# A change to a kernel

A Trainium2 kernel in Tile for eight cores. Each change is traced through the code before it is run; then its result is given, and at the end why.

## The inputs

From the reference program:

~~~python
D_MODEL = 1024
BATCH = 1
SEQ = 2048
DEPTH = 1
HEAD_DIM = 64
A_HEADS = 6
A_WIDTH = A_HEADS * HEAD_DIM
DILATED_PATTERNS = ((128, 1), (512, 4), (2048, 16))
B_HEADS = 6
B_NOPE = 64
B_ROPE = 32
B_VDIM = 64
Q_RANK = 192
KV_RANK = 128
B_WIDTH = B_HEADS * B_VDIM
ROPE_THETA = 10000.0
QBLOCK = 128
C_GROUPS = 4
C_GROUP_DIM = 64
C_WIDTH = C_GROUPS * C_GROUP_DIM
CHUNK = 128
MIX_WIDTH = A_WIDTH + B_WIDTH + C_WIDTH
D_FF = 4 * D_MODEL
ALPHA = (2 * DEPTH) ** 0.25
BETA = (8 * DEPTH) ** -0.25
EPS = 1e-5
NEG_INF = -1e30
OFF_CQ = 3 * A_WIDTH
OFF_CKV = OFF_CQ + Q_RANK
OFF_KPE = OFF_CKV + KV_RANK
OFF_U = OFF_KPE + B_ROPE
OFF_V = OFF_U + C_WIDTH
P_IN = OFF_V + C_WIDTH
kernel_name = 'hybrid_dilated_mla_sgu_deepnorm_encoder'
_first_inputs = setup_float32
_narrow_inputs = setup_float32
~~~

The reference program's inputs, by name, type and shape, before any split over the cores:

~~~text
x: bfloat16 [1, 2048, 1024]
w_in: bfloat16 [1, 1024, 2016]
q_norm: bfloat16 [1, 192]
w_q_up: bfloat16 [1, 192, 576]
kv_norm: bfloat16 [1, 128]
w_kv_up: bfloat16 [1, 128, 768]
sgu_ln_g: bfloat16 [1, 256]
sgu_ln_b: bfloat16 [1, 256]
sgu_w: bfloat16 [1, 4, 128, 128]
sgu_b: bfloat16 [1, 4, 128]
mix_norm: bfloat16 [1, 1024]
w_out: bfloat16 [1, 1024, 1024]
ln1_g: bfloat16 [1, 1024]
ln1_b: bfloat16 [1, 1024]
w_ff1: bfloat16 [1, 1024, 4096]
b_ff1: bfloat16 [1, 4096]
w_ff2: bfloat16 [1, 4096, 1024]
b_ff2: bfloat16 [1, 1024]
ln2_g: bfloat16 [1, 1024]
ln2_b: bfloat16 [1, 1024]
~~~

## The kernel

This version passes the check below.

~~~python
import numpy as np
import ml_dtypes
from concourse import bass, mybir
import concourse.libnrt as libnrt
from concourse.kernels.custom_comms.operand import get_peer_info
AF = mybir.ActivationFunctionType
ALU = mybir.AluOpType
AX = mybir.AxisListType
BF = mybir.dt.bfloat16
F32 = mybir.dt.float32
ds = bass.ds
S, D, DFF = 2048, 1024, 4096
NC, TL = 8, 256
ALPHA = 2.0 ** 0.25
EPS = 1e-5
QS = 96.0 ** -0.5
SLOPES = [float(np.float32(2.0 ** (-8.0 * k / 6))) for k in range(1, 7)]
INVALID = 1e30
ONES = float(np.array([0x3F803F80], np.uint32).view(np.float32)[0])
SHIFT = 64.0
DEN_MAX = 1e33
TALL = 270.0
def input_shard_spec():
    return {"x": (None, ("core_a", "core_b", "hbm"), None)}
def _rope_table():
    inv = 10000.0 ** (-np.arange(0, 32, 2, dtype=np.float32) / np.float32(32))
    ang = np.arange(S, dtype=np.float32)[:, None] * inv[None, :].astype(np.float32)
    c, s = np.cos(ang), np.sin(ang)
    k = np.concatenate([c, c, -s, s], axis=1)
    return np.concatenate([k, k * QS], axis=1).astype(np.float32)
def _dist_table():
    out = np.full((NC, 2, 128, 832), INVALID, np.float32)
    pi = np.arange(128)
    hf, cc, mm = pi // 64, (pi % 64) // 16, pi % 16
    for c in range(NC):
        for e in range(2):
            i = 16 * mm + 4 * cc + 2 * hf + e
            kj = np.arange(384)
            off = kj[None] - 64 - i[:, None]
            kpos = TL * c - 64 + kj
            ok = (np.abs(off) <= 64) & ((kpos >= 0) & (kpos < S))[None]
            out[c, e, :, 0:384] = np.where(ok, np.abs(off), INVALID)
            l = np.arange(128)
            lq = 16 * c + mm
            off = l[None] - lq[:, None]
            for a in range(2):
                ok = (np.abs(off) <= 64) & ((cc % 2) == a)[:, None]
                out[c, e, :, 384 + 128 * a:512 + 128 * a] = np.where(ok, 16 * np.abs(off), INVALID)
            kj = np.arange(192)
            n = 4 * mm + cc
            off = kj[None] - 64 - n[:, None]
            kp = 64 * c - 64 + kj
            ok = (np.abs(off) <= 64) & ((kp >= 0) & (kp < 512))[None]
            out[c, e, :, 640:832] = np.where(ok, 4 * np.abs(off), INVALID)
    return out.astype(ml_dtypes.bfloat16)
def kernel(tc, ins, outs):
    nc = tc.nc
    G = [list(range(NC))]
    x, w_in = ins["x"][0], ins["w_in"][0]
    w_q_up, w_kv_up = ins["w_q_up"][0], ins["w_kv_up"][0]
    sgu_w, w_out = ins["sgu_w"][0], ins["w_out"][0]
    w_ff1, w_ff2 = ins["w_ff1"][0], ins["w_ff2"][0]
    out = outs[0][0]
    ident_d = nc.inline_tensor(np.eye(128).astype(ml_dtypes.bfloat16), name="ident_tab")
    rope_d = nc.inline_tensor(_rope_table(), name="rope_tab")
    dist_d = nc.inline_tensor(_dist_table(), name="dist_tab")
    qsc = np.zeros((128, 3), np.float32)
    for p in range(3):
        qsc[:64, p] = 0.125 / SLOPES[2 * p]
        qsc[64:, p] = 0.125 / SLOPES[2 * p + 1]
    qsc_d = nc.inline_tensor(qsc, name="qscale_tab")
    vall = nc.dram_tensor("v_all", [10 * TL, 384], BF)
    pid = nc.sync.partition_id()
    const = tc.alloc_tile_pool(name="const", bufs=1)
    ps = tc.alloc_tile_pool(name="ps", bufs=1, space=bass.MemoryType.PSUM)
    wk = tc.alloc_tile_pool(name="wk", bufs=2)
    mem = tc.alloc_tile_pool(name="mem", bufs=1)
    def at(off, shape, name, dt=BF, bufs=1):
        return mem.tile(list(shape), dt, name=name, tag=name, offset=off, bufs=bufs)
    def tps(shape):
        return ps.tile(list(shape), BF, name="tps", tag="tps", bufs=1)
    def one(shape=(128, 512), dt=F32):
        return ps.tile(list(shape), dt, name="one", tag="one", bufs=4)
    def acc(shape, tag):
        return ps.tile(list(shape), F32, name=tag, tag=tag, bufs=2 if tag == "acc_m" else 1)
    K = tc.keep_in_program_order
    hold = [None]
    def sdma(out, in_):
        d = K(nc.sync.dma_start(out=out, in_=in_))
        if hold[0] is not None:
            tc.add_manual_dep(d.ins, hold[0].ins.name, mybir.DependencyInfo(mybir.DependencyClass.Sync, mybir.DependencyReason.DATA), reason="issue later")
            hold[0] = None
        return d
    def adma(out, in_):
        return K(nc.scalar.dma_start(out=out, in_=in_))
    def brow(t, key, n, dma=sdma):
        dma(t, ins[key][0:1, :].to_broadcast([128, n]))
    w_in_v = w_in.rearrange("(k p) f -> p k f", p=128)
    ident = const.tile([128, 128], BF, name="ident")
    adma(ident[:], ident_d[:, :])
    x_sb = at(130816, [128, 2, D], "x_sb", BF)
    for qt in range(2):
        sdma(x_sb[:, qt, :], x[qt * 128:(qt + 1) * 128, :])
    w_c = at(97536, [128, 8, 352], "w_c", BF)
    sdma(w_c[:, 0:4, :], w_in_v[:, 0:4, 1152:1504])
    sdma(w_c[:, 4:8, :], w_in_v[:, 4:8, 1152:1504])
    rope = const.tile([128, 2, 128], F32, name="rope")
    sdma(rope[:], rope_d[ds(pid * TL, TL), :].rearrange("(j p) f -> p j f", p=128))
    gn = const.tile([128, 320], BF, name="gn")
    brow(gn[:, 192:320], "kv_norm", 128)
    brow(gn[:, 0:192], "q_norm", 192)
    wkvu = at(181760, [128, 768], "wkvu", BF)
    sdma(wkvu[:], w_kv_up)
    w_kv_in = at(167168, [128, 8, 768], "w_kv_in", BF)
    for k in range(0, 8, 4):
        sdma(w_kv_in[:, k:k + 4, :], w_in_v[:, k:k + 4, 384:1152])
    wqu = at(179456, [96, 2, 576], "wqu", BF)
    sdma(wqu[:], w_q_up.rearrange("(k p) f -> p k f", p=96))
    kT = at(0, [128, 8, 6, TL], "kT", BF)
    w_uv = at(103168, [128, 8, 512], "w_uv", BF)
    sg_g = const.tile([128, 256], BF, name="sg_g")
    sg_b = const.tile([128, 256], BF, name="sg_b")
    rows = const.tile([60, 128], BF, name="rows")
    qscale = const.tile([128, 3], F32, name="qscale")
    w_qa = at(83968, [128, 8, 384], "w_qa", BF)
    sguw = at(142336, [128, 4, 128], "sguw")
    dist = at(139008, [128, 2, 832], "dist", BF)
    kall = at(43264, [128, 10, 768], "kall", BF)
    sdma(qscale[:], qsc_d[:, :])
    def late_loads(after):
        hold[0] = after
        sdma(w_qa[:], w_in_v[:, :, 0:384])
        for r0 in (0, 9):
            sdma(vall[r0 * TL:(r0 + 1) * TL, :].rearrange("(p a) f -> p (a f)", a=2), kall[:, r0, :])
        sdma(dist[:], dist_d[ds(pid, 1)].rearrange("o e p f -> p (o e) f"))
    def sgu_loads():
        sdma(rows[0:32, :], ins["b_ff1"][0].rearrange("(a b) -> a b", b=128))
        sdma(rows[32:36, :], ins["sgu_b"][0])
        for i, key in enumerate(("mix_norm", "ln1_g", "ln1_b")):
            sdma(rows[36 + 8 * i:44 + 8 * i, :], ins[key][0].rearrange("(a b) -> a b", b=128))
        sdma(sguw[:], sgu_w.rearrange("g t s -> t g s"))
        brow(sg_g[:], "sgu_ln_g", 256, sdma)
        brow(sg_b[:], "sgu_ln_b", 256, sdma)
    qT = at(126208, [128, 6, TL], "qT", BF)
    warm = const.tile([128, 512], BF, name="warm")
    nc.vector.memset(warm[:].bitcast(F32), 0.0)
    kT_ones = kT[96:128].rearrange("p r h i -> p (r h i)").bitcast(F32)
    nc.gpsimd.memset(kT_ones[:, 0:3072], ONES)
    nc.vector.memset(kT_ones[:, 3072:6144], ONES)
    nc.vector.memset(qT[96:128].rearrange("p h i -> p (h i)").bitcast(F32), 0.0)
    for r0 in (0, 9):
        nc.vector.memset(kall[:, r0, :].bitcast(F32), 0.0)
    half = const.tile([128, 8], F32, name="half")
    nc.gpsimd.memset(half[:], -0.5)
    kT1 = const.tile([128, 1], BF, name="ones_col")
    nc.gpsimd.memset(kT1[:], 1.0)
    vb = at(24576, [128, 16, 6, 65], "vb", BF)
    v65 = at(121088, [128, 2, 6, 65], "v65")
    nc.gpsimd.memset(v65[:, :, :, 64:65], 1.0)
    wk_k = at(159232, [128, 384], "wk_k")
    nc.vector.tensor_copy(wk_k[:].rearrange("p (h d) -> p h d", h=6), wkvu[:].rearrange("p (h v d) -> p v h d", v=2, d=64)[:, 0])
    wv_v = wkvu[:].rearrange("p (h v d) -> p v h d", v=2, d=64)[:, 1]
    def rsqrt(dst, src, scale, n, eps=EPS, dve=False):
        t = wk.tile([128, 8], F32, name="rs_t", tag="rs_t", bufs=4)
        if dve:
            nc.vector.tensor_scalar(out=t[:, 0:n], in0=src, scalar1=scale, scalar2=eps, op0=ALU.mult, op1=ALU.add)
        else:
            K(nc.gpsimd.tensor_scalar(out=t[:, 0:n], in0=src, scalar1=scale, scalar2=eps, op0=ALU.mult, op1=ALU.add))
        K(nc.gpsimd.tensor_tensor(out=dst, in0=t[:, 0:n], in1=half[:, 0:n], op=ALU.pow))
    A2 = ALPHA * ALPHA
    def mm(out, lhsT, rhs, start, stop):
        K(nc.tensor.matmul(out, lhsT=lhsT, rhs=rhs, start=start, stop=stop))
    def tr_(out, in_):
        K(nc.tensor.transpose(out, in_, ident[:]))
    def keep_warm(n, tag):
        p = acc((128, 512), tag)
        for i in range(n):
            mm(p[:], warm[:, 0:128], warm[:], True, True)
    keep_warm(7, "acc_d")
    xT = at(113920, [128, 8, TL], "xT", BF)
    for qt in range(2):
        for i in range(2):
            p = one((128, 4, 128), BF)
            for k in range(4):
                tr_(p[:, k, :], x_sb[:, qt, (4 * i + k) * 128:(4 * i + k + 1) * 128])
            (nc.scalar.copy if i else nc.vector.tensor_copy)(xT[:, 4 * i:4 * i + 4, qt * 128:(qt + 1) * 128], p[:])
    cqT = at(150784, [96, 4, TL], "cqT")
    ckv_own = at(152832, [128, TL], "ckv_own")
    kown = at(118016, [96, 6, TL], "kown")
    ss = const.tile([128, 2, 2], F32, name="ss")
    rs = const.tile([128, 2, 2], F32, name="rs")
    cps, cns = [], []
    for qt in range(2):
        tok = slice(qt * 128, (qt + 1) * 128)
        p = one()
        cps.append(p)
        for k in range(8):
            mm(p[:, 0:352], xT[:, k, tok], w_c[:, k, :], k == 0, k == 7)
        junk = wk.tile([128, 384], F32, name="junk", tag="junk", bufs=1)
        nc.scalar.activation(junk[:, 0:128], p[:, 192:320], AF.Square, scale=128.0 ** -0.5, accum_out=ss[:, qt, 0:1])
        rsqrt(rs[:, qt, 0:1], ss[:, qt, 0:1], 1.0, 1)
        cn = at(153856 + qt * 1088, [128, 544], f"cn{qt}")
        cns.append(cn)
        ra = wk.tile([128, 32], F32, name="ra", tag="ra")
        rb = wk.tile([128, 32], F32, name="rb", tag="rb")
        nc.vector.tensor_mul(ra[:], p[:, 320:352], rope[:, qt, 0:32])
        nc.vector.tensor_mul(rb[:, 0:16], p[:, 336:352], rope[:, qt, 32:48])
        nc.vector.tensor_mul(rb[:, 16:32], p[:, 320:336], rope[:, qt, 48:64])
        nc.vector.tensor_add(cn[:, 320:352], ra[:], rb[:])
        nc.vector.scalar_tensor_tensor(out=cn[:, 192:320], in0=p[:, 192:320], scalar=rs[:, qt, 0:1], in1=gn[:, 192:320], op0=ALU.mult, op1=ALU.mult)
    keep_warm(4, "acc_m")
    t = tps((32, 2, 128))
    t2 = ps.tile([128, 2, 128], BF, name="acc_d", tag="acc_d", bufs=1)
    for qt in range(2):
        tr_(t[:, qt, :], cns[qt][:, 320:352])
    nc.scalar.copy(kown[64:96, 0, :], t[:].rearrange("p q t -> p (q t)"))
    for qt in range(2):
        tr_(t2[:, qt, :], cns[qt][:, 192:320])
    nc.vector.tensor_copy(ckv_own[:], t2[:].rearrange("p q t -> p (q t)"))
    keep_warm(2, "acc_m")
    nc.vector.tensor_copy(kown[64:96, 1:6, :], kown[64:96, 0:1, :].to_broadcast([32, 5, TL]))
    for pr in range(3):
        p = one((64, 2, TL)) if pr == 0 else acc((64, 2, TL), "acc_m")
        for i in range(2):
            h = 2 * pr + i
            mm(p[:, i, :], wk_k[:, h * 64:(h + 1) * 64], ckv_own[:], True, True)
        kc = (nc.vector.tensor_copy if pr == 1 else nc.scalar.copy)(kown[0:64, 2 * pr:2 * pr + 2, :], p[:])
        if pr == 1:
            hold[0] = kc
    sdma(w_uv[:], w_in_v[:, :, 1504:2016])
    for qt in range(2):
        p = one() if qt else acc((128, 512), "acc_d")
        mm(p[:, 0:384], ckv_own[:, qt * 128:(qt + 1) * 128], wv_v, True, True)
        (nc.scalar.copy if qt else nc.vector.tensor_copy)(v65[:, qt, :, 0:64], p[:, 0:384].rearrange("p (h d) -> p h d", h=6))
    for qt in range(2):
        cn, p = cns[qt], cps[qt]
        junk = wk.tile([128, 384], F32, name="junk", tag="junk", bufs=1)
        nc.scalar.activation(junk[:, 128:320], p[:, 0:192], AF.Square, scale=192.0 ** -0.5, accum_out=ss[:, qt, 1:2])
        rsqrt(rs[:, qt, 1:2], ss[:, qt, 1:2], 1.0, 1)
        cf = wk.tile([128, 192], F32, name="cf", tag="cf", bufs=1)
        nc.vector.scalar_tensor_tensor(out=cf[:], in0=p[:, 0:192], scalar=rs[:, qt, 1:2], in1=gn[:, 0:192], op0=ALU.mult, op1=ALU.mult)
        nc.vector.tensor_copy(cn[:, 0:192], cf[:])
        nc.vector.tensor_sub(cn[:, 352:544], cf[:], cn[:, 0:192])
    zs = [at(160000 + qt * 2048, [128, 512], f"z{qt}", F32) for qt in range(2)]
    def z_proj(qt):
        p = one()
        for k in range(8):
            mm(p[:], xT[:, k, qt * 128:(qt + 1) * 128], w_uv[:, k, :], k == 0, k == 7)
        nc.scalar.activation(zs[qt][:], p[:], AF.Gelu_apprx_tanh)
    qa = at(129280, [128, 3, 2, 128], "qa", BF)
    def q_a(pr):
        p = one()
        for k in range(8):
            mm(p[:, 0:TL], w_qa[:, k, pr * 128:(pr + 1) * 128], xT[:, k, :], k == 0, k == 7)
        pv = p[:, 0:TL].rearrange("p (mm cc hf e) -> p e hf cc mm", cc=4, hf=2, e=2)
        for e in range(2):
            nc.scalar.mul(qa[:, pr, e, :].rearrange("p (hf cc mm) -> p hf cc mm", hf=2, cc=4), pv[:, e], qscale[:, pr:pr + 1])
    def q_in(qt):
        t = tps((128, 4, 128))
        for i, c0 in enumerate((0, 96, 352, 448)):
            tr_(t[0:96, i, :], cns[qt][:, c0:c0 + 96])
        nc.vector.tensor_copy(cqT[:, :, qt * 128:(qt + 1) * 128], t[0:96])
    qbs = {}
    def q_up(qt):
        tok = slice(qt * 128, (qt + 1) * 128)
        bs = [one(), acc((128, 512), "acc_m" if qt else "acc_d")]
        for g in range(2):
            for k in range(4):
                mm(bs[g][:, 0:288], cqT[:, k, tok], wqu[:, k % 2, g * 288:(g + 1) * 288], k == 0, k == 3)
        qb = at(156032, [128, 2, 3, 96], "qb", bufs=2)
        ra = at(158464, [128, 2, 3, 32], "qra", F32)
        rb = at(159232, [128, 2, 3, 32], "qrb", F32)
        def tab(lo, n):
            return rope[:, qt, lo:lo + n].unsqueeze(1).to_broadcast([128, 3, n])
        for g in range(2):
            bv = bs[g][:, 0:288].rearrange("p (h d) -> p h d", h=3)
            nc.scalar.mul(qb[:, g, :, 0:64], bv[:, :, 0:64], QS)
            nc.vector.tensor_mul(ra[:, g], bv[:, :, 64:96], tab(64, 32))
            nc.vector.tensor_mul(rb[:, g, :, 0:16], bv[:, :, 80:96], tab(96, 16))
            nc.vector.tensor_mul(rb[:, g, :, 16:32], bv[:, :, 64:80], tab(112, 16))
        nc.vector.tensor_add(qb[:, :, :, 64:96], ra[:], rb[:])
        qbs[qt] = qb
    def q_out(qt):
        t = tps((96, 6, 128))
        for h in range(6):
            tr_(t[:, h, :], qbs[qt][:, h // 3, h % 3, :])
        nc.vector.tensor_copy(qT[0:96, :, qt * 128:(qt + 1) * 128], t[:])
    kT_own = at(147712, [128, 768], "kT_own", BF)
    kps = [one(), acc((128, 512), "acc_m"), acc((128, 512), "acc_d")]
    for pr in range(3):
        for k in range(8):
            mm(kps[pr][:, 0:TL], w_kv_in[:, k, pr * 128:(pr + 1) * 128], xT[:, k, :], k == 0, k == 7)
        nc.scalar.copy(kT_own[:, pr * TL:(pr + 1) * TL], kps[pr][:, 0:TL])
    q_in(0)
    q_in(1)
    v_own = at(149248, [128, 2, 384], "v_own", BF)
    for qt in range(2):
        p = one()
        for k in range(8):
            mm(p[:, 0:384], xT[:, k, qt * 128:(qt + 1) * 128], w_kv_in[:, k, 384:768], k == 0, k == 7)
        vc = nc.vector.tensor_copy(v_own[:, qt, :], p[:, 0:384])
        if qt == 0:
            q_up(0)
            q_up(1)
    q_out(0)
    q_out(1)
    late_loads(vc)
    vdst = vall[TL:9 * TL, :]
    with tc.collective(replica_groups=G, shared_outs=[kT[0:96], vb[:], kall[:, 1:9, :], vdst], sems=4) as cc:
        i0 = cc.remote_dma_broadcast_einops(kT[0:96].rearrange("p r h i -> p r (h i)"), kown[:].rearrange("p h i -> p (h i)"), remote_sem=cc.sems[0], repeat="R p f -> S p R f")
        i1 = cc.remote_dma_broadcast_einops(vb[:].rearrange("p (r j) h d -> p r (j h d)", r=8), v65[:].rearrange("p j h d -> p (j h d)"), remote_sem=cc.sems[1], repeat="R p f -> S p R f")
        i2 = cc.remote_dma_broadcast_einops(kall[:, 1:9, :], kT_own[:], remote_sem=cc.sems[2], repeat="R p f -> S p R f")
        i3 = cc.remote_dma_broadcast_einops(vdst.rearrange("(r j p) f -> r j p f", r=8, j=2), v_own[:], remote_sem=cc.sems[3], repeat="R p j f -> S R j p f")
        cc.wait_inc(cc.sems[0], i0, acquire=[kT[0:96]])
        cc.wait_inc(cc.sems[1], i1, acquire=[vb[:]])
        cc.wait_inc(cc.sems[2], i2, acquire=[kall[:, 1:9, :]])
        cc.wait_inc(cc.sems[3], i3, acquire=[vdst])
    kwin = at(58624, [128, 3, 768], "kwin", BF)
    for pr in range(3):
        sdma(kwin[:, pr, :].rearrange("p (r i) -> p r i", r=3), kall[:, ds(pid, 3), pr * TL:(pr + 1) * TL])
    V1 = at(63232, [128, 3, 384], "V1", BF)
    sdma(V1[:], vall[ds(pid * TL + 192, 384), :].rearrange("(j p) f -> p j f", p=128))
    V4 = at(65536, [128, 2, 4, 384], "V4", BF)
    sdma(V4[:, 0], vall[ds(pid * TL, 512), :].rearrange("(p r) f -> p r f", r=4))
    sdma(V4[0:64, 1], vall[ds(pid * TL + 512, 256), :].rearrange("(p r) f -> p r f", r=4))
    V16 = at(71680, [128, 16, 384], "V16", BF)
    sdma(V16[:], vdst.rearrange("(l r) f -> l r f", r=16))
    sgu_loads()
    y_c = const.tile([128, 2, 256], BF, name="y_c")
    ssy = const.tile([128, 6], F32, name="ssy")
    rsy = const.tile([128, 6], F32, name="rsy")
    pcol = const.tile([128, 60], F32, name="pcol")
    wsT = at(143360, [128, 4, 128], "wsT")
    w1, w2 = [], []
    w1v = w_ff1.rearrange("(k p) f -> p k f", p=128)
    w2v = w_ff2.rearrange("(k p) f -> p k f", p=128)
    def load_w1(n, off):
        t = at(off, [128, 8, 1024], f"w1_{n}")
        w1.append(t)
        for k in range(0, 8, 4):
            sdma(t[:, k:k + 4, :], w1v[:, k:k + 4, n * 1024:(n + 1) * 1024])
    def load_w2(n, off):
        t = at(off, [128, 8, D], f"w2_{n}")
        w2.append(t)
        for k in range(0, 8, 4):
            sdma(t[:, k:k + 4, :], w2v[:, n * 8 + k:n * 8 + k + 4, :])
    yT = at(134912, [128, 8, TL], "yT", BF)
    def put(src, qt, kk0, nk, eng=0):
        t = ps.tile([128, nk, 128], BF, name="acc_d", tag="acc_d", bufs=1) if eng else tps((128, nk, 128))
        for k in range(nk):
            tr_(t[:, k, :], src[:, k * 128:(k + 1) * 128])
        for k in range(nk):
            dst, m = yT[:, kk0 + k, qt * 128:(qt + 1) * 128], pcol[:, 36 + kk0 + k:37 + kk0 + k]
            if eng:
                nc.scalar.mul(dst, t[:, k, :], m)
            else:
                nc.vector.tensor_scalar_mul(dst, t[:, k, :], m)
    def sgu():
        p = tps((128, 4, 128))
        for g in range(4):
            tr_(p[:, g, :], sguw[:, g, :])
        nc.scalar.copy(wsT[:], p[:])
        yield
        p = one((128, 60), BF)
        K(nc.tensor.transpose(p[:], rows[:], ident[0:60, 0:60]))
        nc.vector.tensor_copy(pcol[:], p[:])
        vns = []
        for qt in range(2):
            z = zs[qt]
            st = wk.tile([128, 6], F32, name="st", tag="st")
            mv = wk.tile([128, 2], F32, name="mv", tag="mv")
            rv = wk.tile([128, 1], F32, name="rv", tag="rv")
            nc.vector.bn_stats(out=st[:], in_=z[:, 256:512])
            nc.vector.bn_aggr(out=mv[:], in_=st[:])
            rsqrt(rv[:], mv[:, 1:2], 1.0, 1, EPS, True)
            vn = wk.tile([128, 256], BF, name="vn", tag="vn", bufs=2)
            nc.vector.tensor_scalar(out=vn[:], in0=z[:, 256:512], scalar1=mv[:, 0:1], scalar2=rv[:], op0=ALU.subtract, op1=ALU.mult)
            K(nc.gpsimd.tensor_mul(vn[:], vn[:], sg_g[:]))
            K(nc.gpsimd.tensor_add(vn[:], vn[:], sg_b[:]))
            vns.append(vn)
            yield
        for _ in range(6):
            yield
        for qt in range(2):
            z, vn = zs[qt], vns[qt]
            p = one()
            for g in range(4):
                mm(p[:, g * 64:(g + 1) * 64], wsT[:, g, :], vn[:, g * 64:(g + 1) * 64], True, True)
            for g in range(4):
                c = slice(g * 64, (g + 1) * 64)
                nc.vector.scalar_tensor_tensor(out=z[:, c], in0=p[:, c], scalar=pcol[:, 32 + g:33 + g], in1=z[:, c], op0=ALU.add, op1=ALU.mult)
            junk = wk.tile([128, 384], F32, name="junk", tag="junk", bufs=1)
            nc.scalar.activation(junk[:, 0:256], z[:, 0:256], AF.Square, scale=1.0 / 16, accum_out=ssy[:, qt:qt + 1])
            rsqrt(rsy[:, qt:qt + 1], ssy[:, qt:qt + 1], A2, 1, EPS * A2)
            yield
            yield
        for qt in range(2):
            nc.scalar.mul(y_c[:, qt, :], zs[qt][:, 0:256], rsy[:, qt:qt + 1])
            yield
        for _ in range(4):
            yield
        for qt in range(2):
            put(y_c[:, qt, :], qt, 6, 2)
            yield
    def shift(h):
        nm = wk.tile([128, 2], BF, name="nm", tag="nm")
        for qt in range(2):
            b = one((128, 2, TL))
            (mm if h < 2 else nc.tensor.matmul)(b[:], lhsT=qT[:, h, qt * 128:(qt + 1) * 128], rhs=kT[:, 0:8:4, h, :], start=True, stop=True)
            nc.vector.tensor_reduce(out=nm[:, qt:qt + 1], in_=b[:], axis=AX.XY, op=ALU.max, negate=True)
        yield
        p = one()
        for qt in range(2):
            (mm if h < 2 else nc.tensor.matmul)(p[96:97, qt * 128:(qt + 1) * 128], lhsT=nm[:, qt:qt + 1], rhs=ident[:], start=True, stop=True)
        lo = wk.tile([97, 2], F32, name="lo", tag="lo")
        nc.vector.tensor_reduce(out=lo[96:97, 0:1], in_=p[96:97, 0:TL], axis=AX.X, op=ALU.min)
        nc.vector.tensor_scalar(out=lo[96:97, 1:2], in0=lo[96:97, 0:1], scalar1=TALL, scalar2=0.0, op0=ALU.add, op1=ALU.min)
        nc.vector.tensor_scalar(out=lo[96:97, 0:1], in0=lo[96:97, 1:2], scalar1=1000.0, scalar2=-SHIFT, op0=ALU.mult, op1=ALU.add)
        nc.vector.tensor_scalar_add(qT[96:97, h, :], p[96:97, 0:TL], lo[96:97, 0:1])
        yield
    yfb = const.tile([128, 2, 6, 64], F32, name="yfb")
    ssb = const.tile([128, 4], F32, name="ssb")
    rda = const.tile([128, 6, 2], F32, name="rda")
    def pass2(h):
        o = acc((128, 2, 65), "acc_m")
        prev = None
        def pv(pe, c):
            for i in range(2):
                for qt in range(2):
                    nc.tensor.matmul(o[:, qt, :], lhsT=pe[:, i, qt * 128:(qt + 1) * 128], rhs=vb[:, c + i, h, :], start=(c + i == 0 and qt == 0), stop=(c + i == 15), skip_group_check=True)
        pend = []
        for c in range(0, 16, 2):
            s = one()
            for i in range(2):
                (mm if h < 3 else nc.tensor.matmul)(s[:, i * TL:(i + 1) * TL], lhsT=kT[:, c // 2, h, i * 128:(i + 1) * 128], rhs=qT[:, h, :], start=True, stop=True)
            pe = at(37056, [128, 2, TL], "pe", BF, bufs=6)
            nc.scalar.activation(pe[:], s[:].rearrange("p (c q) -> p c q", c=2), AF.Exp)
            pend.append((pe, c))
            if len(pend) > 2:
                pv(*pend.pop(0))
            yield
        for a in pend:
            pv(*a)
            yield
        rd = rda[:, h, :].unsqueeze(2)
        nc.vector.tensor_scalar_max(rd, o[:, :, 64:65], 1e-35)
        nc.vector.reciprocal(rd, rd)
        nc.vector.tensor_mul(yfb[:, :, h, :], o[:, :, 0:64], rd.to_broadcast([128, 2, 64]))
        if h == 4:
            for qt in range(2):
                junk = wk.tile([128, 384], F32, name="junk", tag="junk", bufs=1)
                nc.scalar.activation(junk[:, 0:320], yfb[:, qt, 0:5, :].rearrange("p h d -> p (h d)"), AF.Square, scale=384.0 ** -0.5, accum_out=ssb[:, qt:qt + 1])
        if h == 5:
            for qt in range(2):
                junk2 = wk.tile([128, 64], F32, name="junk2", tag="junk2")
                nc.vector.tensor_tensor_reduce(out=junk2[:], in0=yfb[:, qt, 5, :], in1=yfb[:, qt, 5, :], op0=ALU.mult, op1=ALU.add, scale=1.0 / 384, scalar=ssb[:, qt:qt + 1], accum_out=ssb[:, 2 + qt:3 + qt])
            rsqrt(rsy[:, 2:4], ssb[:, 2:4], A2, 2, EPS * A2, True)
    unsafe = [None]
    def check():
        mn = wk.tile([128, 4], F32, name="mn", tag="mn", bufs=1)
        ok = wk.tile([128, 2], BF, name="ok", tag="ok", bufs=1)
        nc.vector.tensor_reduce(out=mn[:, 0:1], in_=rda[:].rearrange("p h q -> p (h q)"), axis=AX.X, op=ALU.min)
        nc.vector.tensor_reduce(out=mn[:, 1:2], in_=rda[:].rearrange("p h q -> p (h q)"), axis=AX.X, op=ALU.max)
        nc.vector.tensor_scalar(out=mn[:, 0:1], in0=mn[:, 0:1], scalar1=1.0 / DEN_MAX, scalar2=1.0, op0=ALU.is_ge, op1=ALU.mult)
        nc.vector.tensor_scalar(out=mn[:, 1:2], in0=mn[:, 1:2], scalar1=DEN_MAX, scalar2=mn[:, 0:1], op0=ALU.is_le, op1=ALU.mult)
        nc.vector.tensor_scalar(out=mn[:, 2:4], in0=ssb[:, 2:4], scalar1=3.0e38, scalar2=mn[:, 1:2], op0=ALU.is_le, op1=ALU.mult)
        nc.vector.tensor_mul(ok[:, 0:1], mn[:, 2:3], mn[:, 3:4])
        p = acc((128, 2, 65), "acc_m").rearrange("p a b -> p (a b)")
        nc.tensor.matmul(p[0:1, 0:1], lhsT=ok[:, 0:1], rhs=kT1[:, 0:1], start=True, stop=True)
        cnt = const.tile([1, 1], mybir.dt.int32, name="cnt")
        nc.vector.tensor_copy(cnt[:], p[0:1, 0:1])
        unsafe[0] = cnt
    def exact():
        banks = ("acc_d", "tps")
        def bank(i):
            return ps.tile([128, 512], F32, name=banks[i % 2], tag=banks[i % 2], bufs=1)
        with tc.For_i(0, 6, 1) as h:
            hs = ds(h, 1)
            nm = wk.tile([128, 2], BF, name="nm1", tag="nm1")
            for qt in range(2):
                pm = wk.tile([128, 4], F32, name="pm", tag="pm")
                for j in range(4):
                    b = bank(j)
                    nc.tensor.matmul(b[:], lhsT=qT[0:96, hs, qt * 128:(qt + 1) * 128], rhs=kT[0:96, 2 * j:2 * j + 2, hs, :], start=True, stop=True)
                    nc.vector.tensor_reduce(out=pm[:, j:j + 1], in_=b[:], axis=AX.X, op=ALU.max)
                nc.vector.tensor_reduce(out=nm[:, qt:qt + 1], in_=pm[:], axis=AX.X, op=ALU.max, negate=True)
            p = bank(0)
            for qt in range(2):
                nc.tensor.matmul(p[96:97, qt * 128:(qt + 1) * 128], lhsT=nm[:, qt:qt + 1], rhs=ident[:], start=True, stop=True)
            nc.vector.tensor_copy(qT[96:97, hs, :], p[96:97, 0:TL].unsqueeze(1))
            o = acc((128, 2, 65), "acc_m")
            for c in range(0, 16, 2):
                s = bank(c // 2 + 1)
                for i in range(2):
                    nc.tensor.matmul(s[:, i * TL:(i + 1) * TL], lhsT=kT[:, c // 2, hs, i * 128:(i + 1) * 128], rhs=qT[:, hs, :], start=True, stop=True)
                pe = at(37056, [128, 2, TL], "pe", BF, bufs=6)
                nc.scalar.activation(pe[:], s[:].rearrange("p (c q) -> p c q", c=2), AF.Exp)
                for i in range(2):
                    for qt in range(2):
                        nc.tensor.matmul(o[:, qt, :], lhsT=pe[:, i, qt * 128:(qt + 1) * 128], rhs=vb[:, c + i, hs, :], start=(c + i == 0 and qt == 0), stop=(c + i == 15), skip_group_check=True)
            r = wk.tile([128, 2, 1], F32, name="rdx", tag="rdx")
            nc.vector.reciprocal(r[:], o[:, :, 64:65])
            nc.vector.tensor_mul(yfb[:, :, hs, :], o[:, :, 0:64].unsqueeze(2), r[:].unsqueeze(2).to_broadcast([128, 2, 1, 64]))
        for qt in range(2):
            junk = wk.tile([128, 384], F32, name="junk", tag="junk", bufs=1)
            nc.scalar.activation(junk[:, 0:384], yfb[:, qt].rearrange("p h d -> p (h d)"), AF.Square, scale=384.0 ** -0.5, accum_out=ssb[:, 2 + qt:3 + qt])
        rsqrt(rsy[:, 2:4], ssb[:, 2:4], A2, 2, EPS * A2, True)
    def dil():
        units = [(e, pr, hh) for e in range(2) for pr in range(3) for hh in range(2)]
        accs, dens = {}, {}
        Pt = [[at(o + 1792 * i, [128, 896], f"P{i}{hh}") for hh, o in enumerate((90624, 118016))] for i in range(2)]
        for a in Pt:
            for P in a:
                nc.vector.memset(P[:, 832:896].bitcast(F32), 0.0)
        def score(e, pr):
            if pr == 0:
                accs[e] = acc((128, 6, 64), "acc_d")
                dens[e] = wk.tile([128, 6, 1], F32, name="den", tag="den", bufs=2)
            Ts, m0, Ps = [], [], []
            qs = [qa[64 * hh:64 * hh + 64, pr, e, :] for hh in range(2)]
            s1 = [one(), one()]
            for hh in range(2):
                (mm if e + pr == 0 else nc.tensor.matmul)(s1[hh][:, 0:384], lhsT=qs[hh], rhs=kwin[64 * hh:64 * hh + 64, pr, 192:576], start=True, stop=True)
            for hh in range(2):
                T = at(83968, [128, 832], "T", F32, bufs=2)
                mx0 = wk.tile([128, 1], F32, name="mx0", tag="mx0", bufs=4)
                nc.vector.tensor_tensor_reduce(out=T[:, 0:384], in0=s1[hh][:, 0:384], in1=dist[:, e, 0:384], op0=ALU.subtract, op1=ALU.max, scale=1.0, scalar=-3.0e38, accum_out=mx0[:])
                Ts.append(T)
                m0.append(mx0)
            yield
            s2 = [one(), one()]
            k16 = [kall[64 * hh:64 * hh + 64, 1:9, pr * TL:(pr + 1) * TL].rearrange("p r (i c) -> p c r i", c=16) for hh in range(2)]
            k4 = [kwin[64 * hh:64 * hh + 64, pr, :].rearrange("p (n r) -> p r n", r=4) for hh in range(2)]
            for a in range(2):
                for hh in range(2):
                    for g in range(4):
                        r0 = e + 2 * (g // 2) + 8 * (g % 2)
                        nc.tensor.matmul(s2[hh][32 * g:32 * g + 32, 128 * a:128 + 128 * a], lhsT=qs[hh][:, 32 * g:32 * g + 32], rhs=k16[hh][:, r0 + 4 * a], start=True, stop=True)
            for hh in range(2):
                for hf in range(2):
                    nc.tensor.matmul(s2[hh][64 * hf:64 * hf + 64, 256:448], lhsT=qs[hh][:, 64 * hf:64 * hf + 64], rhs=k4[hh][:, e + 2 * hf], start=True, stop=True)
            for hh in range(2):
                h, T = 2 * pr + hh, Ts[hh]
                mx = wk.tile([128, 1], F32, name="mx", tag="mx", bufs=4)
                nmx = wk.tile([128, 1], F32, name="nmx", tag="nmx", bufs=4)
                nc.vector.tensor_tensor_reduce(out=T[:, 384:832], in0=s2[hh][:, 0:448], in1=dist[:, e, 384:832], op0=ALU.subtract, op1=ALU.max, scale=1.0, scalar=m0[hh][:], accum_out=mx[:])
                nc.vector.tensor_scalar_mul(nmx[:], mx[:], -SLOPES[h])
                P = Pt[(3 * e + pr) % 2][hh]
                nc.scalar.activation(P[:, 0:832], T[:], AF.Exp, scale=SLOPES[h], bias=nmx[:], accum_out=dens[e][:, h, :])
                Ps.append(P)
            yield
            return Ps
        def tr(P, u):
            t = tps((128, 7, 128))
            for j in range(7):
                nc.tensor.transpose(t[:, j, :], P[:, j * 128:(j + 1) * 128], ident[:])
            PT = at(122624, [128, 7, 128], "PT", BF, bufs=2)
            nc.vector.tensor_copy(PT[:], t[:])
            return PT
        def pv(e, pr, hh, PT):
            o, h = accs[e], 2 * pr + hh
            hc = slice(h * 64, (h + 1) * 64)
            for j in range(3):
                nc.tensor.matmul(o[:, h, :], lhsT=PT[:, j, :], rhs=V1[:, j, hc], start=(h == 0 and j == 0), stop=False, skip_group_check=True)
            for g in range(4):
                r0 = e + 2 * (g // 2) + 8 * (g % 2)
                gs = slice(32 * g, 32 * g + 32)
                for a in range(2):
                    nc.tensor.matmul(o[gs, h, :], lhsT=PT[:, 3 + a, gs], rhs=V16[:, r0 + 4 * a, hc], start=False, stop=False, skip_group_check=True)
            for hf in range(2):
                hs = slice(64 * hf, 64 * hf + 64)
                nc.tensor.matmul(o[hs, h, :], lhsT=PT[:, 5, hs], rhs=V4[:, 0, e + 2 * hf, hc], start=False, stop=False, skip_group_check=True)
                nc.tensor.matmul(o[hs, h, :], lhsT=PT[0:64, 6, hs], rhs=V4[0:64, 1, e + 2 * hf, hc], start=False, stop=(hf == 1), skip_group_check=True)
        def fin(e):
            rd = wk.tile([128, 6, 1], F32, name="rd", tag="rd")
            nc.vector.reciprocal(rd[:], dens[e][:])
            yf = wk.tile([128, 6, 64], F32, name="yf", tag="yf", bufs=1)
            nc.vector.tensor_mul(yf[:], accs[e][:], rd[:].to_broadcast([128, 6, 64]))
            junk = wk.tile([128, 384], F32, name="junk", tag="junk", bufs=1)
            nc.scalar.activation(junk[:, 0:384], yf[:].rearrange("p h d -> p (h d)"), AF.Square, scale=384.0 ** -0.5, accum_out=ssy[:, 4 + e:5 + e])
            rsqrt(rsy[:, 4 + e:5 + e], ssy[:, 4 + e:5 + e], A2, 1, EPS * A2)
            yield
            ya = wk.tile([128, 384], BF, name="ya", tag="ya", bufs=1)
            nc.vector.tensor_scalar_mul(ya[:], yf[:].rearrange("p h d -> p (h d)"), rsy[:, 4 + e:5 + e])
            yield
            if e:
                yield "pause"
            t = tps((128, 3, 128))
            for k in range(3):
                (tr_ if e else lambda o, i: nc.tensor.transpose(o, i, ident[:]))(t[:, k, :], ya[:, k * 128:(k + 1) * 128])
            for k in range(3):
                dst = yT[:, k, :].rearrange("p (mm cc hf e) -> p e hf cc mm", cc=4, hf=2, e=2)[:, e]
                nc.vector.tensor_scalar_mul(dst, t[:, k, :].rearrange("p (hf cc mm) -> p hf cc mm", hf=2, cc=4), pcol[:, 36 + k:37 + k])
            yield
        Pq, PTq = {}, {}
        n = len(units)
        for u in range(n + 3):
            if u < n and u % 2 == 0:
                Pq[u], Pq[u + 1] = yield from score(*units[u][:2])
            if 0 <= u - 2 < n:
                PTq[u - 2] = tr(Pq.pop(u - 2), u - 2)
                yield
            if 0 <= u - 3 < n:
                pv(*units[u - 3], PTq.pop(u - 3))
                yield
                if units[u - 3][1:] == (2, 1):
                    yield from fin(units[u - 3][0])
    D_gen = dil()
    state = {"d": 0.0}
    def step(g, n=1):
        for _ in range(n):
            if g is None or next(g, "end") == "end":
                return False
        return True
    def drain(g):
        for _ in g:
            pass
    def chain(*gs):
        for g in gs:
            yield from g
    p1 = chain(*[shift(h) for h in range(6)])
    step(p1)
    z_proj(0)
    step(p1, 2)
    z_proj(1)
    step(p1)
    load_w1(0, 97536)
    load_w1(1, 167168)
    wo = at(150784, [128, 8, D], "wo", BF)
    w_out_v = w_out.rearrange("(k p) f -> p k f", p=128)
    for k in range(0, 8, 4):
        sdma(wo[:, k:k + 4, :], w_out_v[:, k:k + 4, :])
    sg = sgu()
    rd = [0, 0, 0.3, 1.1, 1.2, 1.2]
    ad = 0.0
    n1 = 4
    for h in range(6):
        while n1 < 2 * (h + 1):
            n1 += 1
            step(p1)
        for i, _ in enumerate(pass2(h)):
            if h >= 3:
                step(sg)
            if h == 1 and i in (5, 7, 9):
                q_a(i // 2 - 2)
            if i in (2, 6):
                step(p1)
                n1 += 1
            ad += rd[h]
            while ad >= 1:
                ad -= 1
                step(D_gen)
    drain(sg)
    check()
    for at_end in D_gen:
        if at_end == "pause":
            break
    def out_proj(qt, hb, kks):
        for kk in kks:
            for j in range(2):
                js = slice(j * 512, (j + 1) * 512)
                if kk < 0:
                    mm(hb[j][:], ident[:], x_sb[:, qt, js], True, False)
                else:
                    mm(hb[j][:], yT[:, kk, qt * 128:(qt + 1) * 128], wo[:, kk, js], False, kk == 5)
    def y_latent():
        nc.vector.tensor_scalar_mul(y_b[:, 0, :], yv[:, 0, :], rsy[:, 2:3])
        nc.scalar.mul(y_b[:, 1, :], yv[:, 1, :], rsy[:, 3:4])
        put(y_b[:, 0, :], 0, 3, 3)
        put(y_b[:, 1, :], 1, 3, 3, 1)
    y_b = const.tile([128, 2, 384], BF, name="y_b")
    yv = yfb[:].rearrange("p q h d -> p q (h d)")
    hb0 = [one(), one()]
    out_proj(0, hb0, (-1, 6, 7))
    hb1 = [one(), one()]
    out_proj(1, hb1, (-1, 6, 7))
    y_latent()
    drain(D_gen)
    out_proj(0, hb0, (0, 1, 2))
    with tc.If(nc.values_load(unsafe[0][0:1, 0:1], min_val=0, max_val=128) < 128):
        exact()
        y_latent()
    out_proj(0, hb0, (3, 4, 5))
    out_proj(1, hb1, (0, 1, 2, 3, 4, 5))
    tabs = {}
    for i, key in enumerate(("ln1_g", "ln1_b", "b_ff2", "ln2_g", "ln2_b")):
        t = at(113920 + 2048 * i, [128, D], key) if i < 4 else const.tile([128, D], BF, name=key)
        brow(t[:], key, D)
        tabs[key] = t
    load_w1(2, 0)
    load_w1(3, 16384)
    load_w2(0, 43264)
    load_w2(1, 59648)
    def stats(hb, eps):
        st = wk.tile([128, 2, 6], F32, name="lst", tag="lst")
        mv = wk.tile([128, 2], F32, name="lmv", tag="lmv")
        rv = wk.tile([128, 1], F32, name="lrv", tag="lrv")
        for j in range(2):
            nc.vector.bn_stats(out=st[:, j, :], in_=hb[j][:])
        nc.vector.bn_aggr(out=mv[:], in_=st[:].rearrange("p a b -> p (a b)"))
        rsqrt(rv[:], mv[:, 1:2], 1.0, 1, eps, True)
        return mv, rv
    xn = at(76032, [128, 2, D], "xn", BF)
    x1T = [at(80128 + 2048 * i, [128, 4, TL], f"x1T{i}") for i in range(2)]
    res = at(84224, [128, 2, D], "res", BF)
    y2 = at(92416, [128, 2, D], "y2", BF)
    hT = at(150784, [128, 32, TL], "hT", BF)
    def norm1(qt, hb):
        mv, rv = stats(hb, EPS / A2)
        nb = wk.tile([128, 1], F32, name="lnb", tag="lnb")
        nc.vector.tensor_scalar(out=nb[:], in0=mv[:, 0:1], scalar1=rv[:], scalar2=-1.0, op0=ALU.mult, op1=ALU.mult)
        nc.scalar.activation(xn[:, qt, 0:512], hb[0][:], AF.Identity, scale=rv[:], bias=nb[:])
        nc.vector.tensor_scalar(out=xn[:, qt, 512:1024], in0=hb[1][:], scalar1=mv[:, 0:1], scalar2=rv[:], op0=ALU.subtract, op1=ALU.mult)
        for i in range(2):
            p = one((128, 4, 128), BF) if i else tps((128, 4, 128))
            for k in range(4):
                nc.tensor.transpose(p[:, k, :], xn[:, qt, (4 * i + k) * 128:(4 * i + k + 1) * 128], ident[:])
            for k in range(4):
                c = 4 * i + k
                dst, g, b = x1T[i][:, k, qt * 128:(qt + 1) * 128], pcol[:, 44 + c:45 + c], pcol[:, 52 + c:53 + c]
                if i:
                    nc.scalar.activation(dst, p[:, k, :], AF.Identity, scale=g, bias=b)
                else:
                    nc.vector.tensor_scalar(out=dst, in0=p[:, k, :], scalar1=g, scalar2=b, op0=ALU.mult, op1=ALU.add)
    def ff1(f0, nf, t0, nt):
        p = one()
        rl = at(147200, [128, 512], "rl", BF, bufs=3)
        for i in range(nf):
            f, c = f0 + i, slice(i * nt, (i + 1) * nt)
            for k in range(8):
                nc.tensor.matmul(p[:, c], lhsT=w1[f // 8][:, k, (f % 8) * 128:(f % 8 + 1) * 128], rhs=x1T[k // 4][:, k % 4, t0:t0 + nt], start=(k == 0), stop=(k == 7))
            nc.scalar.activation(rl[:, c], p[:, c], AF.Relu, bias=pcol[:, f:f + 1])
        r = rl[:].rearrange("p (f t) -> p f t", f=nf)
        nc.vector.tensor_mul(hT[:, f0:f0 + nf, t0:t0 + nt], r, r)
    norm1(0, hb0)
    for f in (0, 4):
        ff1(f, 4, 0, 128)
    norm1(1, hb1)
    for f in (0, 4):
        ff1(f, 4, 128, 128)
    load_w2(2, 130816)
    bb = at(32768, [128, D], "bb", F32)
    K(nc.vector.scalar_tensor_tensor(out=bb[:], in0=tabs["ln1_b"][:], scalar=ALPHA, in1=tabs["b_ff2"][:], op0=ALU.mult, op1=ALU.add))
    for qt in range(2):
        t = at(36864, [128, D], "rt", F32)
        K(nc.vector.scalar_tensor_tensor(out=t[:], in0=xn[:, qt, :], scalar=ALPHA, in1=tabs["ln1_g"][:], op0=ALU.mult, op1=ALU.mult))
        K(nc.vector.tensor_add(res[:, qt, :], t[:], bb[:]))
    for f in range(8, 32, 2):
        ff1(f, 2, 0, TL)
        if f == 10:
            load_w2(3, 97536)
    yo = at(0, [128, 2, 8, D], "yo", BF)
    outv = out.rearrange("(r j p) d -> p j r d", p=128, j=2)
    for qt in range(2):
        hb = []
        for j in range(2):
            js = slice(j * 512, (j + 1) * 512)
            b = one()
            hb.append(b)
            nc.tensor.matmul(b[:], lhsT=ident[:], rhs=res[:, qt, js], start=True, stop=False)
            for f in range(32):
                nc.tensor.matmul(b[:], lhsT=hT[:, f, qt * 128:(qt + 1) * 128], rhs=w2[f // 8][:, f % 8, js], start=False, stop=(f == 31))
        mv, rv = stats(hb, EPS)
        t = at(32768, [128, 512], "lt0", F32)
        u = at(34816, [128, 512], "lt1")
        nc.vector.scalar_tensor_tensor(out=t[:], in0=hb[0][:], scalar=mv[:, 0:1], in1=tabs["ln2_g"][:, 0:512], op0=ALU.subtract, op1=ALU.mult)
        nb = wk.tile([128, 1], F32, name="lnb", tag="lnb")
        nc.vector.tensor_scalar(out=nb[:], in0=mv[:, 0:1], scalar1=rv[:], scalar2=-1.0, op0=ALU.mult, op1=ALU.mult)
        nc.scalar.activation(u[:], hb[1][:], AF.Identity, scale=rv[:], bias=nb[:])
        nc.vector.scalar_tensor_tensor(out=y2[:, qt, 0:512], in0=t[:], scalar=rv[:], in1=tabs["ln2_b"][:, 0:512], op0=ALU.mult, op1=ALU.add)
        nc.vector.tensor_mul(u[:], u[:], tabs["ln2_g"][:, 512:1024])
        nc.vector.tensor_add(y2[:, qt, 512:1024], u[:], tabs["ln2_b"][:, 512:1024])
        with tc.collective(replica_groups=G, shared_outs=[yo[:, qt]], sems=2, stream=f"out{qt}") as cc:
            for arm in tc.SwitchCoreId(n=128, engines=[mybir.EngineType.Pool, mybir.EngineType.SP]):
                node, r = arm.pa.node_id, arm.logical % 8
                base = arm.logical - r
                def pa_of(rank):
                    return libnrt.PhysicalAddress.from_phys(libnrt.logical_to_physical_core_id(base + rank, node), node_id=node)
                if r != 0:
                    pi = get_peer_info(arm.pa, pa_of(0))
                    for j in range(2):
                        js = slice(j * 512, (j + 1) * 512)
                        cc.remote_dma(yo[:, qt, r, js], y2[:, qt, js], remote_sem=cc.sems[j], pid=pi.peer_pid, routing_id=pi.peer_routing_id, dma_engine_mask=pi.peer_dma_mask)
                else:
                    cc.wait_entry_barrier(synchronizes=[])
                    tot = sum(bin(get_peer_info(pa_of(q), arm.pa).peer_dma_mask).count("1") for q in range(1, 8))
                    for j in range(2):
                        js = slice(j * 512, (j + 1) * 512)
                        nc.sync.dma_start(out=outv[:, qt, 0, js], in_=y2[:, qt, js])
                    for j in range(2):
                        js = slice(j * 512, (j + 1) * 512)
                        cc.wait_inc(cc.sems[j], tot, acquire=[yo[:, qt, :, js]])
                        nc.sync.dma_start(out=outv[:, qt, 1:8, js], in_=yo[:, qt, 1:8, js])
    mem.release()
    wk.release()
    ps.release()
    const.release()
~~~

## The check

Each version is built for the chip and then run in the instruction-level simulator with its race detector on. The run must end, and the outputs must be finite and agree with the reference within bounds. A version can fail by a data race, a semaphore race, a deadlock, NaN or inf, wrong values, a read of memory that it has not written, or a refusal by the build. The simulator fills memory that was never written with NaN and refuses most reads of bytes that still belong to an earlier tile. Tile gives a tile its slot at its first write; tiles of one tag take their slots in the order in which the code first writes them, while other ready work may be reordered; a deadlock over slots is found when the kernel is built. The race detector takes semaphore waits and drains, with what follows from them, as order. Queue order serves between TensorE's matmuls and transposes, except in the row-tile case below; on another engine it does not order a compute instruction's write after an earlier compute instruction's read, whatever the distance. It also counts as data races, when nothing orders them, two engines on one PSUM bank and 32-partition quadrant, reads included; two matmuls from different row tiles of one tiling mode into one bank and quadrant; and two Pool instructions in which different Q7 cores both read or both write the same 16 partitions, the cores being counted from each operand's start partition. A wait on an engine's compute instruction covers its earlier compute instructions. Most reads of SBUF or PSUM bytes last written under another tensor's name are refused, padding included.

## Change 1, to the kernel above

~~~diff
--- before.py
+++ after.py
@@ -246,7 +246,7 @@
         p = one()
         for k in range(8):
             mm(p[:], xT[:, k, qt * 128:(qt + 1) * 128], w_uv[:, k, :], k == 0, k == 7)
-        nc.scalar.activation(zs[qt][:], p[:], AF.Gelu_apprx_tanh)
+        K(nc.scalar.activation(zs[qt][:], p[:], AF.Gelu_apprx_tanh))
     qa = at(129280, [128, 3, 2, 128], "qa", BF)
     def q_a(pr):
         p = one()
@@ -434,7 +434,9 @@
             for i in range(2):
                 (mm if h < 3 else nc.tensor.matmul)(s[:, i * TL:(i + 1) * TL], lhsT=kT[:, c // 2, h, i * 128:(i + 1) * 128], rhs=qT[:, h, :], start=True, stop=True)
             pe = at(37056, [128, 2, TL], "pe", BF, bufs=6)
-            nc.scalar.activation(pe[:], s[:].rearrange("p (c q) -> p c q", c=2), AF.Exp)
+            ex = nc.scalar.activation(pe[:], s[:].rearrange("p (c q) -> p c q", c=2), AF.Exp)
+            if h < 2:
+                K(ex)
             pend.append((pe, c))
             if len(pend) > 2:
                 pv(*pend.pop(0))
@@ -619,11 +621,7 @@
         for g in gs:
             yield from g
     p1 = chain(*[shift(h) for h in range(6)])
-    step(p1)
-    z_proj(0)
     step(p1, 2)
-    z_proj(1)
-    step(p1)
     load_w1(0, 97536)
     load_w1(1, 167168)
     wo = at(150784, [128, 8, D], "wo", BF)
@@ -633,7 +631,7 @@
     sg = sgu()
     rd = [0, 0, 0.3, 1.1, 1.2, 1.2]
     ad = 0.0
-    n1 = 4
+    n1 = 2
     for h in range(6):
         while n1 < 2 * (h + 1):
             n1 += 1
@@ -641,6 +639,9 @@
         for i, _ in enumerate(pass2(h)):
             if h >= 3:
                 step(sg)
+            if h == 0 and i == 7:
+                z_proj(0)
+                z_proj(1)
             if h == 1 and i in (5, 7, 9):
                 q_a(i // 2 - 2)
             if i in (2, 6):
~~~

### Trace

1. The diff, in order.
- `z_proj`: the Gelu goes through `K`. It reads a bank of tag `one` and writes `zs[qt]` (160000 + 2048·qt).
- `pass2`: the Exp is named `ex` and put through `K` for h < 2. Its operands stay: `s` (tag `one`), `pe` (six slots at 37056).
- Top level: one `step(p1)`, both `z_proj` calls and a final `step(p1)` leave. `step(p1, 2)` stays, so two steps run before the loads where four did.
- `n1` starts at 2.
- In the loop, `h == 0 and i == 7` emits `z_proj(0)` and `z_proj(1)`. They now follow the statements that load `w1_0`, `w1_1` and `wo`.

2. Does `K` order all engines in one chain, or each by itself? In the passing code `wo` (150784 to 167168) covers `zs` (160000 to 164096). Its K'd load therefore waits for the release of `zs`, whose last reader is `nc.scalar.mul(y_c[:, qt, :], zs[qt][:, 0:256], ...)` in `sgu`. Before that reader, `sgu` issues K'd PE transposes and matmuls, written after the `wo` load. One global chain would already be a cycle there, so the chain must be per engine.

3. ACT chain: eight Exps of h=0 (c = 0 to 14), gelu 0, gelu 1, eight Exps of h=1. When the generator yields i=7, the Exp for c=14 has been emitted, so the Gelus follow it. Gelu 1 needs only the `z_proj(1)` matmuls. Those are K'd on PE behind the `s` matmuls of c=14 and ahead of h=1. Does any PE instruction before them need a later ACT instruction? The scores of h=0 need banks freed by Exps of h=0, which precede. No cycle arises on ACT and PE alone.

4. Tag `one`, four banks. Late in h=0 the first writes are: s12 (i=6), the `p` of `shift(1)`, s14 (i=7), z0, z1, then s0 of h=1. The banks of s10 and s12 are released by Exps that precede the Gelus. The `p` of `shift(1)` is released by vector reads that depend on nothing later. The tag closes.

5. Step counts. Each `shift` has two yields. Two initial steps finish `shift(0)`. At h=0, `while n1 < 2` does nothing; i=2 runs the two maxima of `shift(1)`, i=6 its row write; n1 becomes 4. At h=1, `while n1 < 4` does nothing and `shift(2)` runs. At h=4 `shift(5)` completes, with n1=12; at h=5 `step` meets an exhausted generator and returns False. The middle trip h=2 starts with n1=6, after `shift(2)`. So row 96 of `qT[:, h]` always has its shift emitted before `pass2(h)`.

6. Writes of `qT[96:97, 1, :]` now fall among the reads of `qT[:, 0, :]`. These are different bytes, and Tile tracks the dependencies; the h=1 reads come later and wait for them. The bytes were first written by `nc.vector.memset(qT[96:128]...)`.

7. Operands of the moved projections. `xT` is at 113920 to 118016; nothing loaded before i=7 covers it, and `w1_0` ends at 97536 + 16384 = 113920 exactly. `w_uv` is at 103168 to 111360, inside `w1_0`. So `w1_0`'s load is now written before the readers of `w_uv`. Could it destroy `w_uv`? A tile gets its slot at its first write, and a release depends on all accessors of the tile, those later in the code included. The load of `w1_0` thus waits until the last matmul of `z_proj(1)`.

8. Does that wait close a cycle through SP? The SP chain is `sgu_loads`, w1_0 (two), w1_1 (two), wo (two), then the later tables. `z_proj` needs `xT`, `w_uv` and a bank, none delivered by an SP load from w1_0 on. The passes need `kT`, `qT` and `vb`, delivered before. SP stands still until h=0 has run, with no one in h=0 waiting on it. The first reader of `w1` is `ff1`, far later.

9. The harder place is `wo` against `zs`. Formerly the Gelus were written before the `wo` load. Now the `wo` load is earlier in the code while `zs` has no first write until the Gelu. If `wo` took its place first, `zs` would wait for its release, whose readers `out_proj` need all of `yT`, which needs `y_c`, which needs `zs`: a deadlock at build. Which goes first?

10. `wo` cannot go before the w1_0 load on the kept SP queue, and that one waits for the last matmul of `z_proj(1)` (step 7). `zs[0]` needs only `z_proj(0)`, a group of eight 512-column matmuls earlier (about 1.7 µs at 216 ns each by the Trainium skill's TensorE page). The Exps take about 0.6 µs each at the ScalarE page's 186 + 0.833·512 ns, so the Exps c=12 and c=14 and gelu 0 fit within the two groups. `zs[0]` is therefore ahead comfortably.

11. For `zs[1]`, gelu 1 becomes ready at the same last matmul that frees `w_uv`. ACT has nothing else ready: h=1 Exps are K'd behind gelu 1, and the q_a copies and `wsT` copy depend on later K'd matmuls. SP must issue four DMAs (w1_0, w1_1) before `wo`. With scheduling that follows engine time, gelu 1 is taken first. No printed edge forces it, however; the scheduler's tie rule is not printed, and a pure program-order pick would favour `wo`. That remains a risk, not a certainty.

12. Once `zs` holds its place, `wo` waits for `sgu`, as before. `sgu` first steps at h=3, after the Gelus of h=0; its `z[:, 256:512]` is written under the name `z{qt}`. The SP queue holds nothing else that `sgu` needs: `rows`, `sguw`, `sg_g` and `sg_b` precede w1_0.

13. `q_a` at h=1, i = 5, 7, 9 gives pr 0, 1, 2; a pass has 8 + 2 yields, so i=9 exists. It reads `w_qa` (83968 to 90112) before `dil` writes `T` there: `rd` is 0 for h=0 and h=1. Its values do not change.

14. Legality and values: Gelu and Exp keep their operands, PSUM in and SBUF out; matmul flags are unchanged, and `o` still starts once in its bank. The moved z matmuls start and stop in their own bank. No arithmetic changes, and Tile makes the semaphores, so neither wrong values nor races show.

15. Weighing: the slot order of `wo` and `zs[1]` is the single serious risk and would appear as a build deadlock. The riskiest new access is the read of `w_uv` after the written load of `w1_0`; the release over all accessors closes it, and the same wait, with the four DMAs ahead of `wo`, keeps `zs` first. The forecast is that it passes, with a deadlock as the alternative.

Verdict before the run: it passes the check (chance of passing: 64 in 100).

### Result

The version deadlocked.

~~~text
concourse.bass_interp.DeadlockException: Deadlock detected!
Tile one_608 (needed by I-609, InstMatmult from kernel.py::172) is waiting for a slot of tag 'one' (without tag= or offset=, a tile's tag is its name) of pool 'ps' (bufs=4); all of that tag's slots are held by one_566, one_576, one_598, one_603.
Tile z0_292 (needed by I-575, InstActivation from kernel.py::249) is waiting for a slot of tag 'z0' (without tag= or offset=, a tile's tag is its name) of pool 'mem' (bufs=1); live tiles on the bytes of that tag's free slots: wo_483.
If the tiles on a line above must be live at the same time, raise bufs= for their tag or give some of them another tag.
If tiles on the same bytes must be live at the same time, give one of them other bytes, for example with offset= or a larger ring window.
Core 0, ins I-585, InstActivation from kernel.py::249 deadlocked waiting for instruction I-575, InstActivation from kernel.py::249 to start in instruction I-585
Core 0, ins I-602, InstActivation from kernel.py::437 deadlocked waiting for instruction I-585, InstActivation from kernel.py::249 to start in instruction I-602
Core 0, ins I-607, InstActivation from kernel.py::437 deadlocked waiting for instruction I-602, InstActivation from kernel.py::437 to start in instruction I-607
Core 0, ins I-610, InstMatmult from kernel.py::172 deadlocked waiting for instruction I-609, InstMatmult from kernel.py::172 to start in instruction I-610
Core 0, ins I-612, InstActivation from kernel.py::437 deadlocked waiting for instruction I-610, InstMatmult from kernel.py::172 to complete in instruction I-612
Core 0, ins I-612, InstActivation from kernel.py::437 deadlocked waiting for instruction I-609, InstMatmult from kernel.py::172 to complete in instruction I-612
Core 0, ins I-612, InstActivation from kernel.py::437 deadlocked waiting for instruction I-607, InstActivation from kernel.py::437 to start in instruction I-612
[cut]
~~~

## Trying a fix

Step 9 named this deadlock. Gelu 0, I-575, needs `z0_292` at 160000, but `wo_483` (150784 to 167168) is live there: Tile keeps first writes on shared bytes in program order. The `wo` load must follow both Gelus in the code; `one_608` and the waiting Exps only follow.

~~~diff
--- before.py
+++ after.py
@@ -627,6 +627,4 @@
     wo = at(150784, [128, 8, D], "wo", BF)
     w_out_v = w_out.rearrange("(k p) f -> p k f", p=128)
-    for k in range(0, 8, 4):
-        sdma(wo[:, k:k + 4, :], w_out_v[:, k:k + 4, :])
     sg = sgu()
     rd = [0, 0, 0.3, 1.1, 1.2, 1.2]
@@ -643,4 +641,6 @@
                 z_proj(0)
                 z_proj(1)
+                for k in range(0, 8, 4):
+                    sdma(wo[:, k:k + 4, :], w_out_v[:, k:k + 4, :])
             if h == 1 and i in (5, 7, 9):
                 q_a(i // 2 - 2)
~~~

Both halves of `zs` are now first written before `wo`, so `wo` waits for `sgu` as in the passing kernel. The SP sequence stays w1_0, w1_1, `wo`. `w1_0` may stay early, since `w_uv` was written before it and its release counts the later matmuls. No tile, byte or bank is added. What remains is a second fault in the moved projections' banks or kept ACT order; steps 3 and 4 close both, so the risk is small. Chance of passing: 90 in 100.

The patched version passed the check.

The run bears out the `wo` load's place in the code as the fault; the patched version was not run on a chip. The patch cures it: the Gelus stay in h=0, under `K`, and the `w1` loads stay early. It gives up only the `wo` load's early place in the code, which in change 1 put it ahead of the Gelus; from its new place it waits for `sgu`, as in the original kernel. Any later place ahead of `out_proj` that keeps the SP order would also put the Gelus first.

## Why change 1 failed

Tiles placed by offset on the same bytes are first written in program order, each after the last use of those written earlier there. With `wo` ahead of the Gelus in the code, `zs` waits for the last reader of `wo` in `out_proj`, which itself needs `zs` by way of `y_c` and `yT`. In the original kernel both `z_proj` calls stood before the loads.

On a chip. The build stops while the instructions are being ordered, so no program exists and nothing reaches a chip.

The trace in hindsight. Step 9 posed the right question and described the circle. Step 10 closed it wrongly: "`zs[0]` is therefore ahead comfortably." It treated hardware durations as the order of the slots. Its two figures follow from the pages (0.6 µs an Exp, about 1.7 µs a group), though the fit leaves out any table load between Exp and Gelu. Whatever the durations, the order of first writes on shared bytes is that of the code, and `wo` stood first.

Step 7's wait does exist: `w_uv` must be released before `w1_0` is written. But it ties the loads to the last PE matmul of `z_proj(1)`, not to any ACT instruction. It delays the load of `wo` and does not put a Gelu before it.

Step 8 left the bytes of `zs` out of what `z_proj` needs, and step 3 did the same with "Gelu 1 needs only the `z_proj(1)` matmuls." Step 11 took the question for an unprinted tie rule and left it open only for `zs[1]`. There is no tie: both halves of `zs` come after `wo`. Its "gelu 1 is taken first" fails too, since gelu 1 also stands behind gelu 0 through `K`. Step 4's closing of tag `one` and step 15's "keeps `zs` first" fall with step 10.

To carry over. When a tile's first write is moved behind the code of a load onto the same bytes, and the load's tile is released only through results of the first tile, the build deadlocks: first writes on shared bytes keep program order, and estimated engine times do not change it.
